# A change to a kernel

A Trainium2 kernel in raw Bass for eight cores. Each change is traced through the code before it is run; then its result is given, and at the end why.

## The inputs

From the reference program:

~~~python
D_MODEL = 2048
BATCH = 4
SEQ = 2048
DEPTH = 2
BRANCH_WIDTH = 1024
N_BRANCH = 3
CONV_A_WIDTH = 3
POOL_WINDOWS = (2, 4, 8, 16)
N_POOL_GROUPS = len(POOL_WINDOWS)
POOL_GROUP_WIDTH = BRANCH_WIDTH // N_POOL_GROUPS
CONV_C_WIDTH = 31
PLE_DIM = 256
RMS_EPS = 1e-6
LN_EPS = 1e-5
N_BRANCH_SLICES = 9
IN_COLS = N_BRANCH_SLICES * BRANCH_WIDTH + N_BRANCH * D_MODEL
kernel_name = "hybrid_conv_pool_conformer_gated_merge"
def setup_inputs(seed: int = 0) -> dict:
    key = jax.random.key(seed)
    ks = jax.random.split(key, 16)
    f32 = jnp.float32
    d, e = D_MODEL, BRANCH_WIDTH
    nrm = lambda k, shape, scale: jax.random.normal(k, shape, f32) * scale
    return {
        "x": nrm(ks[0], (BATCH, SEQ, d), 1.0),
        "p": nrm(ks[1], (DEPTH, BATCH, SEQ, PLE_DIM), 1.0),
        "norm_g": 1.0 + nrm(ks[2], (DEPTH, d), 0.05),
        "w_in": nrm(ks[3], (DEPTH, d, IN_COLS), d ** -0.5),
        "conv_a_w": nrm(ks[4], (DEPTH, CONV_A_WIDTH, e), CONV_A_WIDTH ** -0.5),
        "pool_w": nrm(ks[5], (DEPTH, N_POOL_GROUPS, POOL_GROUP_WIDTH, POOL_GROUP_WIDTH), POOL_GROUP_WIDTH ** -0.5),
        "pool_scale": 1.0 + nrm(ks[6], (DEPTH, e), 0.1),
        "conv_c_w": nrm(ks[7], (DEPTH, CONV_C_WIDTH, e), CONV_C_WIDTH ** -0.5),
        "conv_c_b": nrm(ks[8], (DEPTH, e), 0.02),
        "ln_c_g": 1.0 + nrm(ks[9], (DEPTH, e), 0.05),
        "ln_c_b": nrm(ks[10], (DEPTH, e), 0.02),
        "w_branch_out": nrm(ks[11], (DEPTH, N_BRANCH, e, d), e ** -0.5),
        "w_o": nrm(ks[12], (DEPTH, d, d), d ** -0.5),
        "w_ple_gate": nrm(ks[13], (DEPTH, d, d), d ** -0.5),
        "w_ple_proj": nrm(ks[14], (DEPTH, PLE_DIM, d), PLE_DIM ** -0.5),
        "final_norm_g": 1.0 + nrm(ks[15], (d,), 0.05),
    }
~~~

## The kernel

This version passes the check below. Parts that the changes do not touch are left out, as marked.

~~~python
from contextlib import ExitStack
from collections import deque
import numpy as np
import concourse.bass as bass
import concourse.mybir as mybir
from concourse.bass_utils import run_bass_kernel_spmd
F32 = mybir.dt.float32
BF16 = mybir.dt.bfloat16
AF = mybir.ActivationFunctionType
ALU = mybir.AluOpType
D = 2048
E = 1024
SEQ = 2048
BATCH = 4
DEPTH = 2
PLE = 256
IN_COLS = 15360
HALO = 62
TOK = 1024
TL = TOK + HALO
NCORES = 8
RMS_EPS = 1e-6
LN_EPS = 1e-5
NPAR = 48 + 2 * 304 + 2
C_RMS_EPS = 48 + 2 * 304
ENGS = ("pe", "act", "dve", "pool", "sp")
# ... lines 27 to 44 left out
class Sched:
# ... lines 46 to 49 left out
    def _add_dep(self, op, dep):
# ... lines 51 to 55 left out
        if not dep.is_dma:
            dep.signal = True
    def op(self, eng, meth, kw=None, reads=(), writes=(), dma_sem=None):
        o = Op(eng, meth, kw)
        if dma_sem is not None:
            o.is_dma = True
            o.dsem = dma_sem
            self.dma_counts[dma_sem] = self.dma_counts.get(dma_sem, 0) + 16
            o.dcount = self.dma_counts[dma_sem]
        for r in reads:
            self._add_dep(o, r.writer)
        for w in writes:
            self._add_dep(o, w.writer)
            for rd in w.readers.values():
                self._add_dep(o, rd)
        for w in writes:
            w.writer = o
            w.readers = {}
        for r in reads:
            r.readers[id(o) if o.is_dma else o.eng] = o
        self.ops[eng].append(o)
        return o
# ... lines 78 to 131 left out
        self.lo, self.n, self.nt = lo, n, nt
R_L = [
# ... lines 134 to 137 left out
R_POOL = [Rng(15, 357, 3), Rng(45, 347, 3)]
R_FINAL = Rng(62, 512, 2)
def _par_base(l):
    return 48 + l * 304
def build_program(depth_run=DEPTH):
    nc = bass.Bass("TRN2", target_bir_lowering=False)
    xT = nc.dram_tensor("xT", [D, TL], F32, kind="ExternalInput").ap()
    pT = nc.dram_tensor("pT", [DEPTH, PLE, TL], F32, kind="ExternalInput").ap()
    par_d = nc.dram_tensor("par", [128, NPAR], F32, kind="ExternalInput").ap()
    icnt_d = nc.dram_tensor("icnt", [128, 64], F32, kind="ExternalInput").ap()
    w_in = nc.dram_tensor("w_in", [DEPTH, D, IN_COLS], F32, kind="ExternalInput").ap()
    pool_w = nc.dram_tensor("pool_w", [DEPTH, 4, 256, 256], F32, kind="ExternalInput").ap()
    w_bo = nc.dram_tensor("w_branch_out", [DEPTH, 3, E, D], F32, kind="ExternalInput").ap()
    w_o = nc.dram_tensor("w_o", [DEPTH, D, D], F32, kind="ExternalInput").ap()
    w_pg = nc.dram_tensor("w_ple_gate", [DEPTH, D, D], F32, kind="ExternalInput").ap()
    w_pp = nc.dram_tensor("w_ple_proj", [DEPTH, PLE, D], F32, kind="ExternalInput").ap()
    h_keep = nc.dram_tensor("h_keep", [6 * 128, TL], F32, kind="Internal").ap()
    outT = nc.dram_tensor("outT", [D, TOK], F32, kind="ExternalOutput").ap()
    S = Sched(nc)
    dma_names = ["x0", "x1", "x2", "x3", "x4", "x5", "x6", "x7", "x8", "x9", "x10", "x11", "icnt", "w0", "w1", "w2", "w3", "par", "p", "hw0", "hw1", "hw2", "hw3", "hw4", "hw5", "hr0", "hr1", "hr2", "hr3", "hr4", "hr5", "ring0", "ring1", "side0", "side1", ] + ["late0", "late1", "lates0", "lates1"] + [f"out{i}" for i in range(24)]
    def ACT(out, in_, func, reads, writes, **kw):
        S.op("act", "activation", dict(out=out, in_=in_, func=func, **kw), reads, writes)
    def TT(out, in0, in1, op, reads, writes):
        S.op("dve", "tensor_tensor", dict(out=out, in0=in0, in1=in1, op=op), reads, writes)
    def TS(out, in0, s1, s2, op0, op1, reads, writes):
        kw = dict(out=out, in0=in0, scalar1=s1, scalar2=s2, op0=op0)
        if op1 is not None:
            kw["op1"] = op1
        S.op("dve", "tensor_scalar", kw, reads, writes)
    def STT(out, in0, scalar, in1, op0, op1, reads, writes):
        S.op("dve", "scalar_tensor_tensor", dict(out=out, in0=in0, scalar=scalar, in1=in1, op0=op0, op1=op1), reads, writes)
    def RECIP(out, in_, reads, writes):
        S.op("dve", "reciprocal", dict(out=out, in_=in_), reads, writes)
    def MM(out, lhsT, rhs, start, stop, reads, writes):
        S.op("pe", "matmul", dict(out=out, lhsT=lhsT, rhs=rhs, start=start, stop=stop), reads, writes)
    def DMA(eng, out, in_, reads, writes, sem):
        S.op(eng, "dma_start", dict(out=out, in_=in_), reads, writes, dma_sem=sem)
    with ExitStack() as es:
        ec = es.enter_context
        h = ec(nc.sbuf_tensor("h", [128, 16, TL], F32))
        xn = ec(nc.sbuf_tensor("xn", [128, 16, TL], BF16))
        acc = ec(nc.sbuf_tensor("acc", [128, 16, TL], BF16))
        yb = ec(nc.sbuf_tensor("yb", [128, 8, TL], BF16))
        ring = ec(nc.sbuf_tensor("ring", [128, 2, 16, 256], BF16))
        side = ec(nc.sbuf_tensor("side", [128, 2, 2, 256], BF16))
        pTs = ec(nc.sbuf_tensor("pTs", [128, 2, TL], BF16))
        par = ec(nc.sbuf_tensor("par_s", [128, NPAR], F32))
        icnt = ec(nc.sbuf_tensor("icnt_s", [128, 64], F32))
        ones = ec(nc.sbuf_tensor("ones_s", [128, 128], BF16))
        tmp16 = ec(nc.sbuf_tensor("tmp16", [128, 16], F32))
        Tt = ec(nc.sbuf_tensor("Tt", [128, 6, TL], F32))
        psa = ec(nc.psum_tensor("psa", [128, 8, 512], F32))
        s_pe, s_act, s_dve, s_pool, s_sp = [ec(nc.semaphore(n)) for n in ("s_pe", "s_act", "s_dve", "s_pool", "s_sp")]
        dlist = [ec(nc.semaphore(f"d{i}")) for i in range(len(dma_names))]
        dsems = dict(zip(dma_names, dlist))
        r_bank = [Res(f"bank{i}") for i in range(8)]
        r_h = [[Res(f"h{k}a"), Res(f"h{k}b")] for k in range(16)]
        r_keep = [Res(f"keep{k}") for k in range(6)]
        r_xn = [Res(f"xn{k}") for k in range(16)]
        r_acc = [Res(f"acc{k}") for k in range(16)]
        r_yb = [Res(f"yb{k}") for k in range(8)]
        r_ring = [Res("ring0"), Res("ring1")]
        r_side = [Res("side0"), Res("side1")]
        r_p = Res("p")
        r_par = Res("par")
        r_icnt = Res("icnt")
        r_ones = Res("ones")
        r_tmp16 = Res("tmp16")
        r_Ta = [Res(f"T{i}a") for i in range(6)]
# ... lines 207 to 209 left out
        def bg(n):
            for _ in range(min(n, len(bgq))):
                bgq.popleft()()
        def VH(i):
            k = 12 + i // 2
            v = h[:, k, :].bitcast(BF16)
            return v[:, (i % 2) * TL:(i % 2 + 1) * TL], [r_h[k][i % 2]]
        def TF(i):
            return Tt[:, i, :], [r_Ta[i], r_Tb[i]]
        def TB(i, half):
            v = Tt[:, i, :].bitcast(BF16)
            return v[:, half * TL:(half + 1) * TL], [r_Ta[i] if half == 0 else r_Tb[i]]
        def v3(ap2d, R):
            return ap2d[:, R.lo:TL].rearrange("p (j n) -> p j n", n=R.n)
        class PGrp:
            def __init__(self, base, nt):
                self.base, self.nt = base, nt
                self.res = r_bank[base:base + nt]
        def pv(g, R):
            return psa[:, g.base:g.base + R.nt, 0:R.n]
        def pcol(c):
            return par[:, c:c + 1]
        state = {"pg": 0, "ring": 0, "side": 0, "reserved": set()}
        def next_pg(nt):
            b = state["pg"]
            for _ in range(8):
                if b + nt > 8:
                    b = 0
                if not (set(range(b, b + nt)) & state["reserved"]):
                    break
                b += nt
            assert b + nt <= 8 and not (set(range(b, b + nt)) & state["reserved"])
            state["pg"] = b + nt
            return PGrp(b, nt)
        def load_main(src2d, kch):
            s = state["ring"]
            state["ring"] ^= 1
            DMA("pool", ring[:, s, 0:kch, :], src2d.rearrange("(k p) c -> p k c", p=128), [], [r_ring[s]], f"ring{s}")
            return s
        def load_main512(src2d):
            s = state["ring"]
            state["ring"] ^= 1
            dst = ring[:, s, :, :].rearrange("p (k a) c -> p k (a c)", a=2)
            DMA("pool", dst, src2d.rearrange("(k p) c -> p k c", p=128), [], [r_ring[s]], f"ring{s}")
            return s
        def load_side(src2d):
            s = state["side"]
            state["side"] ^= 1
            DMA("pool", side[:, s, :, :], src2d.rearrange("(k p) c -> p k c", p=128), [], [r_side[s]], f"side{s}")
            return s
        def mm_group(steps, R, at=None):
            g = next_pg(R.nt)
            ns = len(steps)
            for i, (lhsT, rhs2d, shift, reads) in enumerate(steps):
                if at is not None and i in at:
                    at[i]()
                for tt in range(R.nt):
                    lo = R.lo + tt * R.n + shift
                    MM(psa[:, g.base + tt, 0:R.n], lhsT, rhs2d[:, lo:lo + R.n], (i == 0), (i == ns - 1), reads, g.res)
            return g
        def proj_steps(slot, coff, src, r_src):
            return [(ring[:, slot, k, coff:coff + 128], src[:, k, :], 0, [r_ring[slot], r_src[k]]) for k in range(16)]
        r_x = [[Res(f"x{t}_{i4}") for i4 in range(4)] for t in range(3)]
        r_w0 = [Res(f"w0_{i}") for i in range(4)]
        XT = [(t * 362, t * 362 + 362) for t in range(3)]
        stage = [v.rearrange("p a t -> p (a t)").bitcast(F32)[:, 0:4096].rearrange("p (k c) -> p k c", c=256)
                 for v in (yb[:, :, :], xn[:, 8:16, :])]
        def stage_load(s):
            src = w_in[0][:, 7 * E + s * 256: 7 * E + s * 256 + 256].rearrange("(k p) c -> p k c", p=128)
            for i in range(2):
                DMA("sp", stage[s][:, 8 * i:8 * i + 8, :], src[:, 8 * i:8 * i + 8, :], [], [r_w0[2 * s + i]], f"w{2 * s + i}")
        def x_load(t):
            lo, hi = XT[t]
            for i4 in range(4):
                DMA("sp", h[:, 4 * i4:4 * i4 + 4, lo:hi],
                    xT[512 * i4:512 * i4 + 512, lo:hi].rearrange("(k p) t -> p k t", p=128), [], [r_x[t][i4]], f"x{t * 4 + i4}")
        def stage_cast(s, i, eng):
            dst, src = ring[:, s, 8 * i:8 * i + 8, :], stage[s][:, 8 * i:8 * i + 8, :]
            reads = [r_w0[2 * s + i]] + (r_yb if s == 0 else r_xn[8:16])
            if eng == "act":
                ACT(dst, src, AF.Copy, reads, [r_ring[s]])
            else:
                S.op(eng, "tensor_copy", dict(out=dst, in_=src), reads, [r_ring[s]])
        DMA("sp", par[:, :], par_d, [], [r_par], "par")
        stage_load(0)
        x_load(0)
        stage_load(1)
        x_load(1)
        x_load(2)
        DMA("sp", icnt[:, :], icnt_d, [], [r_icnt], "icnt")
        stage_cast(0, 0, "dve")
        stage_cast(0, 1, "act")
        stage_cast(1, 0, "pool")
        stage_cast(1, 1, "pool")
        S.op("dve", "memset", dict(ap=ones[:, :], constant=1.0), [], [r_ones])
        def rms_sq(k, R):
            if k % 2 == 0:
                sq, r_sq = TB(5, (k // 2) % 2)
                ACT(sq[:, R.lo:TL], h[:, k, R.lo:TL], AF.Square, r_h[k], r_sq)
            else:
                sq, r_sq = TB(4, (k // 2) % 2)
                TT(sq[:, R.lo:TL], h[:, k, R.lo:TL], h[:, k, R.lo:TL], ALU.mult, r_h[k], r_sq)
            return sq, r_sq
# ... lines 313 to 327 left out
        def sq_split(R):
            ssum, r_ss = TF(4)
            hi, r_hi = TB(5, 0)
            lo, r_lo = TB(5, 1)
            ACT(hi[:, R.lo:TL], ssum[:, R.lo:TL], AF.Copy, r_ss, r_hi)
            TT(lo[:, R.lo:TL], ssum[:, R.lo:TL], hi[:, R.lo:TL], ALU.subtract, r_ss + r_hi, r_lo)
            return [(hi, r_hi), (lo, r_lo)]
# ... lines 335 to 339 left out
        def rms_stats(R):
# ... lines 341 to 343 left out
            return rms_finish(g, R)
        def norm_col(l, k):
            return pcol(l * 16 + k)
        def first_gates(l, slots):
            rs, r_rs = TF(4)
            r_rst = [Res(f"rs{t}") for t in range(3)]
            r_xgt = [[Res(f"xg{t}_{k}") for k in range(16)] for t in range(3)]
            r_sgt = [Res(f"sg{c}") for c in range(4)]
            sqv = [v[:, 0:1448].rearrange("p (k n) -> p k n", k=4) for v in
                   (Tt[:, 5, :].bitcast(BF16), pTs[:, :, :].rearrange("p a t -> p (a t)"), Tt[:, 3, :].bitcast(BF16))]
            r_sqv = [r_Ta[5], r_p, r_Ta[3]]
            def w(c, k):
                return ring[:, slots[c // 2], k, (c % 2) * 128:(c % 2) * 128 + 128], [r_ring[slots[c // 2]]]
            def gate_mm(c, t, k, bank):
                lo, hi = XT[t]
                lhsT, r_w = w(c, k)
                MM(psa[:, bank, 0:362], lhsT, acc[:, k, lo:hi], (k == 0), (k == 15), r_w + [r_xgt[t][k], r_acc[k]], [r_bank[bank]])
            def gate_raw(c, t, bank):
                lo, hi = XT[t]
                sg, r_sg = TF(c)
                TT(sg[:, lo:hi], psa[:, bank, 0:362], rs[:, lo:hi], ALU.mult, [r_bank[bank], r_rst[t]] + r_rs, r_sg if c == 3 else [r_sgt[c]])
            def gate_sig(c):
                sg, r_sg = TF(c)
                ACT(sg, sg, AF.Sigmoid, [r_sgt[c]] if c < 3 else r_sg, r_sg)
            def xn_part(t, ks):
                lo, hi = XT[t]
                for k in ks:
                    STT(xn[:, k, lo:hi], h[:, k, lo:hi], norm_col(l, k), rs[:, lo:hi], ALU.mult, ALU.mult,
                        [r_x[t][k // 4], r_par, r_rst[t], r_ring[1]] + r_rs + r_h[k], [r_xn[k]] if t == 2 else [])
            for t, (lo, hi) in enumerate(XT):
                base = 3 * (t % 2)
                sb = 6 + t % 2
                for i4 in range(4):
                    q = (t * 4 + i4) % 3
                    ACT(sqv[q], h[:, 4 * i4:4 * i4 + 4, lo:hi], AF.Square,
                        [r_x[t][i4]] + [r for k in range(4 * i4, 4 * i4 + 4) for r in r_h[k]], [r_sqv[q]])
                    for k in range(4 * i4, 4 * i4 + 4):
                        xg, src, reads = acc[:, k, lo:hi], h[:, k, lo:hi], [r_x[t][i4], r_par] + r_h[k]
                        if k % 4 == 3:
                            ACT(xg, src, AF.Copy, reads, [r_xgt[t][k]], scale=norm_col(l, k))
                        else:
                            TS(xg, src, norm_col(l, k), None, ALU.mult, None, reads, [r_xgt[t][k]])
                        for c in range(2):
                            gate_mm(c, t, k, base + c)
                    for k in range(4 * i4, 4 * i4 + 4):
                        MM(psa[:, sb, 0:362], ones[:, :], sqv[q][:, k % 4, :], (k == 0), (k == 15), [r_ones, r_sqv[q]], [r_bank[sb]])
                    if t:
                        xn_part(t - 1, range(4 * i4, 4 * i4 + 4))
                ACT(rs[:, lo:hi], psa[:, sb, 0:362], AF.Ln, [r_bank[sb], r_par], [r_rst[t]], scale=1.0 / D, bias=pcol(C_RMS_EPS))
                ACT(rs[:, lo:hi], rs[:, lo:hi], AF.Exp, [r_rst[t]], [r_rst[t]], scale=-0.5)
                for k in range(16):
                    gate_mm(2, t, k, base + 2)
                for c in range(3):
                    gate_raw(c, t, base + c)
            for t in range(3):
                for k in range(16):
                    gate_mm(3, t, k, 3 + t)
            xn_part(2, range(16))
            for t in range(3):
                gate_raw(3, t, 3 + t)
            for c in range(4):
                gate_sig(c)
            state["pg"] = 0
        def next_gates(l, slots):
            R = R_L[l][0]
            rs, r_rs = TF(5)
            parts = [r_Ta[5], r_Tb[5]]
            bank = [6, 7, 6]
            def stat(t):
                lo = R.lo + t * R.n
                steps = state["sq_steps"]
                for i, (v, r_v) in enumerate(steps):
                    MM(psa[:, bank[t], 0:R.n], ones[:, :], v[:, lo:lo + R.n], (i == 0), (i == len(steps) - 1), [r_ones] + r_v, [r_bank[bank[t]]])
# ... lines 417 to 449 left out
        for l in range(depth_run):
            R_in, R_out = R_L[l]
            PB = _par_base(l)
            wl = w_in[l]
            LO = R_out.lo
            gate_slots = [0, 1] if l == 0 else [load_main(wl[:, 7 * E + j * 256: 7 * E + j * 256 + 256], 16) for j in range(2)]
            (first_gates if l == 0 else next_gates)(l, gate_slots)
            def merge_branch(b):
                for q in range(4):
                    sgs = []
                    for hpair in range(2):
                        d0c = q * 4 + hpair * 2
                        c0 = 9216 + b * 2048 + d0c * 128
                        slot = load_main(wl[:, c0:c0 + 256], 16)
                        for jj in range(2):
                            g = mm_group(proj_steps(slot, jj * 128, xn, r_xn), R_out)
                            sg, r_sg = TF(hpair * 2 + jj)
                            ACT(v3(sg, R_out), pv(g, R_out), AF.Sigmoid, g.res, r_sg)
                            sgs.append((sg, r_sg))
                            bg(3)
                    slot = load_main512(w_bo[l, b][:, q * 512:(q + 1) * 512])
                    wv = ring[:, slot, :, :].rearrange("p (k a) c -> p k (a c)", a=2)
                    for jj in range(4):
                        d = q * 4 + jj
                        steps = [(wv[:, k, jj * 128:(jj + 1) * 128], yb[:, k, :], 0, [r_ring[slot], r_yb[k]]) for k in range(8)]
                        g = mm_group(steps, R_out)
                        sg, r_sg = sgs[jj]
                        if b == 0:
                            TT(v3(acc[:, d, :], R_out), pv(g, R_out), v3(sg, R_out), ALU.mult, g.res + r_sg, [r_acc[d]])
                        else:
                            t, r_t = TF(4 + (jj % 2))
                            TT(v3(t, R_out), pv(g, R_out), v3(sg, R_out), ALU.mult, g.res + r_sg, r_t)
                            TT(acc[:, d, LO:TL], acc[:, d, LO:TL], t[:, LO:TL], ALU.add, [r_acc[d]] + r_t, [r_acc[d]])
                        bg(1)
# ... lines 484 to 494 left out
            for j in range(4):
                u = [2 * j, 2 * j + 1]
                SG = [TF(u[0] % 4), TF(u[1] % 4)]
                if j >= 2:
                    slot = load_main(wl[:, 7 * E + u[0] * 128: 7 * E + u[0] * 128 + 256], 16)
                    for i in range(2):
                        g = mm_group(proj_steps(slot, i * 128, xn, r_xn), R_in)
                        ACT(v3(SG[i][0], R_in), pv(g, R_in), AF.Sigmoid, g.res, SG[i][1])
                        bg(4)
                slot = load_main(wl[:, 6 * E + u[0] * 128: 6 * E + u[0] * 128 + 256], 16)
                for i in range(2):
                    g = mm_group(proj_steps(slot, i * 128, xn, r_xn), R_in)
                    Vi, r_Vi = VH(u[i])
                    TT(v3(Vi, R_in), pv(g, R_in), v3(SG[i][0], R_in), ALU.mult, g.res + SG[i][1], r_Vi)
# ... lines 509 to 511 left out
            for j in range(4):
                u = [2 * j, 2 * j + 1]
                RA = R_CONV3[l]
                tA = [TF(0), TF(1)]
                cv = [TF(2), TF(3)]
                slot = load_main(wl[:, 0 * E + u[0] * 128: 0 * E + u[0] * 128 + 256], 16)
                for i in range(2):
                    g = mm_group(proj_steps(slot, i * 128, xn, r_xn), RA)
                    ACT(v3(tA[i][0], RA), pv(g, RA), AF.Copy, g.res, tA[i][1])
                    bg(3)
                slot = load_main(wl[:, 2 * E + u[0] * 128: 2 * E + u[0] * 128 + 256], 16)
                for i in range(2):
                    g = mm_group(proj_steps(slot, i * 128, xn, r_xn), RA)
                    cx, r_cx = tA[i]
                    co, r_co = cv[i]
# ... lines 527 to 529 left out
                    for sh in (1, 2):
                        STT(co[:, LO:TL], cx[:, LO - sh:TL - sh], pcol(wc + 2 - sh), co[:, LO:TL], ALU.mult, ALU.add,
                            r_cx + r_co + [r_par], r_co)
                    bg(1)
                slot = load_main(wl[:, 1 * E + u[0] * 128: 1 * E + u[0] * 128 + 256], 16)
                for i in range(2):
                    g = mm_group(proj_steps(slot, i * 128, xn, r_xn), R_out)
                    co, r_co = cv[i]
                    TT(v3(co, R_out), pv(g, R_out), v3(co, R_out), ALU.mult, g.res + r_co, r_co)
                    bg(3)
                slot = load_main(wl[:, 3 * E + u[0] * 128: 3 * E + u[0] * 128 + 256], 16)
                for i in range(2):
                    g = mm_group(proj_steps(slot, i * 128, xn, r_xn), R_out)
                    sz, r_sz = tA[i]
                    co, r_co = cv[i]
# ... lines 545 to 548 left out
            for j in range(4):
                u = [2 * j, 2 * j + 1]
                wlen = 2 ** (j + 1)
                RP = R_POOL[l]
                U = [TF(0), TF(1)]
                XY = [TF(2), TF(3)]
                P = [TB(4, 0), TB(4, 1)]
                slot = load_main(wl[:, 4 * E + u[0] * 128: 4 * E + u[0] * 128 + 256], 16)
                for i in range(2):
                    g = mm_group(proj_steps(slot, i * 128, xn, r_xn), RP)
                    Ui, r_Ui = U[i]
                    ACT(v3(Ui, RP), pv(g, RP), AF.Copy, g.res, r_Ui)
# ... lines 561 to 573 left out
                    Pi, r_Pi = P[i]
                    STT(Pi[:, LO:TL], src[:, LO:TL], 1.0 / wlen, Ui[:, LO:TL], ALU.mult, ALU.subtract, r_src + r_Ui, r_Pi)
                    TT(tmp16[:, :], src[:, HALO:HALO + 16], icnt[:, j * 16:(j + 1) * 16], ALU.mult, r_src + [r_icnt], [r_tmp16])
                    TT(Pi[:, HALO:HALO + 16], tmp16[:, :], Ui[:, HALO:HALO + 16], ALU.subtract, [r_tmp16] + r_Ui, r_Pi)
                slot = load_main(wl[:, 5 * E + u[0] * 128: 5 * E + u[0] * 128 + 256], 16)
                for i in range(2):
                    g = mm_group(proj_steps(slot, i * 128, xn, r_xn), R_out)
                    ACT(v3(U[i][0], R_out), pv(g, R_out), AF.Silu, g.res, U[i][1])
                    bg(3)
# ... lines 583 to 589 left out
            def cz_proj(jj, i):
                g = mm_group(proj_steps(cz_slot[jj], i * 128, xn, r_xn), R_out)
                Z, r_Z = TF(i)
                ACT(v3(Z, R_out), pv(g, R_out), AF.Silu, g.res, r_Z)
                return 2 * jj + i, Z, r_Z
            def cz_norm(ui, Z, r_Z):
                a, r_a = TF(2)
                s, r_s = TF(5)
                Vi, r_Vi = VH(ui)
                TT(a[:, LO:TL], Vi[:, LO:TL], mu[:, LO:TL], ALU.subtract, r_Vi + r_mu, r_a)
                TT(a[:, LO:TL], a[:, LO:TL], rstd[:, LO:TL], ALU.mult, r_a + r_rstd, r_a)
                ACT(s[:, LO:TL], a[:, LO:TL], AF.Silu, r_a + [r_par], r_s, bias=pcol(PB + 48 + ui), scale=pcol(PB + 40 + ui))
                TT(yb[:, ui, LO:TL], s[:, LO:TL], Z[:, LO:TL], ALU.mult, r_s + r_Z, [r_yb[ui]])
            bg(len(bgq))
            cz_slot = {0: load_main(wl[:, 8 * E: 8 * E + 256], 16)}
            pre = [cz_proj(0, 0), cz_proj(0, 1)]
            steps = [(ones[:, :], VH(k)[0], 0, [r_ones] + VH(k)[1]) for k in range(8)]
            g1 = mm_group(steps, R_out)
            mu, r_mu = TF(3)
# ... lines 609 to 629 left out
            for o in pre:
                cz_norm(*o)
            for j in range(1, 4):
                cz_slot[j] = load_main(wl[:, 8 * E + 2 * j * 128: 8 * E + 2 * j * 128 + 256], 16)
                for i in range(2):
                    cz_norm(*cz_proj(j, i))
            for k in range(10, 16):
                if l == 0:
                    DMA("sp", h[:, k, :], xT[k * 128:(k + 1) * 128, :], [], r_h[k], f"hr{k - 10}")
                else:
                    DMA("sp", h[:, k, :], h_keep[(k - 10) * 128:(k - 9) * 128, :], [r_keep[k - 10]], r_h[k], f"hr{k - 10}")
            merge_branch(2)
            for q in range(8):
                slot = load_main(w_o[l][:, q * 256:(q + 1) * 256], 16)
                for i in range(2):
                    oc = q * 2 + i
                    g = mm_group(proj_steps(slot, i * 128, acc, r_acc), R_out)
                    TT(v3(h[:, oc, :], R_out), pv(g, R_out), v3(h[:, oc, :], R_out), ALU.add, g.res + r_h[oc], r_h[oc])
                    ACT(xn[:, oc, LO:TL], h[:, oc, LO:TL], AF.Copy, r_h[oc], [r_xn[oc]])
# ... lines 649 to 651 left out
            def load_late(i):
                accf = acc[:, :, :].rearrange("p a t -> p (a t)")
                for base, size, rows, w, held, name in ((2 * TL, 4096, r_acc[2:10], w_pg, late, "late"), (10 * TL, 512, r_acc[10:12], w_pp, late_side, "lates")):
                    ws = accf[:, base + i * size:base + (i + 1) * size].rearrange("p (k c) -> p k c", c=256)
                    r_w = Res(f"{name}{i}")
                    DMA("pool", ws, w[l][:, (6 + i) * 256:(7 + i) * 256].rearrange("(k p) c -> p k c", p=128), [], [r_w] + rows, f"{name}{i}")
                    held.append((ws, r_w))
            for q in range(4 if last else 8):
                if last and q == 3:
                    load_late(0)
                slot = load_main(w_pg[l][:, q * 256:(q + 1) * 256], 16)
                ss = load_side(w_pp[l][:, q * 256:(q + 1) * 256])
                sgs = []
                for i in range(2):
                    g = mm_group(proj_steps(slot, i * 128, xn, r_xn), R_out)
                    sg, r_sg = TF(i)
                    ACT(v3(sg, R_out), pv(g, R_out), AF.Sigmoid, g.res, r_sg)
# ... lines 669 to 691 left out
        l = depth_run - 1
        load_late(1)
        sq_steps = sq_split(R_FINAL)
        t_slots = [(ring[:, load_main(w_pg[l][:, q * 256:(q + 1) * 256], 16), :, :], r_ring[q % 2]) for q in (4, 5)] + late
        t_sides = [(side[:, load_side(w_pp[l][:, q * 256:(q + 1) * 256]), :, :], r_side[q % 2]) for q in (4, 5)] + late_side
        rs = acc[:, 0:2, :].rearrange("p a t -> p (a t)").bitcast(F32)
        tiles = [(HALO, 512), (HALO + 512, 256), (HALO + 768, 256)]
        r_rst = [Res(f"rst{ti}") for ti in range(3)]
        r_sqt = [[Res(f"sqt{ti}_{j}") for j in range(8)] for ti in range(3)]
        def out_stats(ti):
            lo, n = tiles[ti]
            b = next_pg(1).base
# ... lines 704 to 708 left out
        def out_part(ti, k2):
            lo, n = tiles[ti]
            r_o = [Res(f"o{ti}_{k2}_{i}") for i in range(2)]
            for i in range(2):
                k = 2 * k2 + i
                S.op("dve", "scalar_tensor_tensor",
                     dict(out=h[:, k, lo:lo + n], in0=h[:, k, lo:lo + n], scalar=pcol(32 + k), in1=rs[:, lo:lo + n], op0=ALU.mult, op1=ALU.mult),
                     r_h[k] + [r_par, r_rst[ti]], [r_o[i]])
            r_d = Res(f"d{ti}_{k2}")
            r_out.append(r_d)
            DMA("sp", outT[k2 * 256:(k2 + 1) * 256, lo - HALO:lo - HALO + n].rearrange("(k p) t -> p k t", p=128),
                h[:, 2 * k2:2 * k2 + 2, lo:lo + n], r_o, [r_d], f"out{ti * 8 + k2}")
        for ti, (lo, n) in enumerate(tiles):
# ... lines 722 to 754 left out
def _pack_params(norm_g, conv_a_w, pool_scale, conv_c_w, conv_c_b, ln_c_g, ln_c_b, final_norm_g):
    par = np.zeros((128, NPAR), dtype=np.float32)
    for l in range(DEPTH):
        par[:, l * 16:(l + 1) * 16] = norm_g[l].reshape(16, 128).T
        B = _par_base(l)
        par[:, B:B + 24] = conv_a_w[l].reshape(3, 8, 128).transpose(2, 1, 0).reshape(128, 24)
        par[:, B + 24:B + 32] = pool_scale[l].reshape(8, 128).T
        par[:, B + 32:B + 40] = conv_c_b[l].reshape(8, 128).T
        par[:, B + 40:B + 48] = ln_c_g[l].reshape(8, 128).T
        par[:, B + 48:B + 56] = ln_c_b[l].reshape(8, 128).T
        par[:, B + 56:B + 304] = conv_c_w[l].reshape(31, 8, 128).transpose(2, 1, 0).reshape(128, 248)
    par[:, 32:48] = final_norm_g.reshape(16, 128).T
    par[:, C_RMS_EPS] = RMS_EPS
    par[:, C_RMS_EPS + 1] = LN_EPS
    return par
def _icnt_table(half):
    t = np.zeros((128, 64), dtype=np.float32)
    for g, w in enumerate((2, 4, 8, 16)):
        for i in range(16):
            pos = half * TOK + i
            t[:, g * 16 + i] = np.float32(1.0) / np.float32(min(pos + 1, w))
    return t
_NC_CACHE = {}
def kernel(x, p, norm_g, w_in, conv_a_w, pool_w, pool_scale, conv_c_w, conv_c_b,
           ln_c_g, ln_c_b, w_branch_out, w_o, w_ple_gate, w_ple_proj, final_norm_g):
    f = lambda a: np.ascontiguousarray(np.asarray(a, dtype=np.float32))
    x, p = f(x), f(p)
    w_in, pool_w, w_branch_out, w_o, w_ple_gate, w_ple_proj = map(f, (w_in, pool_w, w_branch_out, w_o, w_ple_gate, w_ple_proj))
    par = _pack_params(*map(f, (norm_g, conv_a_w, pool_scale, conv_c_w, conv_c_b, ln_c_g, ln_c_b, final_norm_g)))
    if "nc" not in _NC_CACHE:
        _NC_CACHE["nc"] = build_program()
    nc = _NC_CACHE["nc"]
    in_maps = []
    for c in range(NCORES):
        b, half = c // 2, c % 2
        xT = np.zeros((D, TL), dtype=np.float32)
        pT = np.zeros((DEPTH, PLE, TL), dtype=np.float32)
        g0 = half * TOK - HALO
        s0 = max(g0, 0)
        xT[:, s0 - g0:] = x[b, s0:half * TOK + TOK, :].T
        for l in range(DEPTH):
            pT[l][:, s0 - g0:] = p[l, b, s0:half * TOK + TOK, :].T
        in_maps.append({
            "xT": xT, "pT": pT, "par": par, "icnt": _icnt_table(half),
            "w_in": w_in, "pool_w": pool_w, "w_branch_out": w_branch_out, "w_o": w_o,
            "w_ple_gate": w_ple_gate, "w_ple_proj": w_ple_proj,
        })
    res = run_bass_kernel_spmd(nc, in_maps, core_ids=list(range(NCORES)))
    out = np.empty((BATCH, SEQ, D), dtype=np.float32)
    for c in range(NCORES):
        b, half = c // 2, c % 2
        out[b, half * TOK:(half + 1) * TOK, :] = res.results[c]["outT"].T
    return out
~~~

## The check

Each version is built for the chip and then run in the instruction-level simulator with its race detector on. The run must end, and the outputs must be finite and agree with the reference within bounds. A version can fail by a data race, a semaphore race, a deadlock, NaN or inf, wrong values, a read of memory that it has not written, or a refusal by the build. The simulator fills memory that was never written with NaN and refuses most reads of bytes that still belong to an earlier tile.

## Change 1, to the kernel above

~~~diff
--- before.py
+++ after.py
@@ -145,12 +145,12 @@
     pT = nc.dram_tensor("pT", [DEPTH, PLE, TL], F32, kind="ExternalInput").ap()
     par_d = nc.dram_tensor("par", [128, NPAR], F32, kind="ExternalInput").ap()
     icnt_d = nc.dram_tensor("icnt", [128, 64], F32, kind="ExternalInput").ap()
-    w_in = nc.dram_tensor("w_in", [DEPTH, D, IN_COLS], F32, kind="ExternalInput").ap()
-    pool_w = nc.dram_tensor("pool_w", [DEPTH, 4, 256, 256], F32, kind="ExternalInput").ap()
-    w_bo = nc.dram_tensor("w_branch_out", [DEPTH, 3, E, D], F32, kind="ExternalInput").ap()
-    w_o = nc.dram_tensor("w_o", [DEPTH, D, D], F32, kind="ExternalInput").ap()
-    w_pg = nc.dram_tensor("w_ple_gate", [DEPTH, D, D], F32, kind="ExternalInput").ap()
-    w_pp = nc.dram_tensor("w_ple_proj", [DEPTH, PLE, D], F32, kind="ExternalInput").ap()
+    w_in = nc.dram_tensor("w_in", [DEPTH, IN_COLS // 256, 128, 4096], F32, kind="ExternalInput").ap()
+    pool_w = nc.dram_tensor("pool_w", [DEPTH, 4, 128, 512], F32, kind="ExternalInput").ap()
+    w_bo = nc.dram_tensor("w_branch_out", [DEPTH, 3, 4, 128, 4096], F32, kind="ExternalInput").ap()
+    w_o = nc.dram_tensor("w_o", [DEPTH, 8, 128, 4096], F32, kind="ExternalInput").ap()
+    w_pg = nc.dram_tensor("w_ple_gate", [DEPTH, 8, 128, 4096], F32, kind="ExternalInput").ap()
+    w_pp = nc.dram_tensor("w_ple_proj", [DEPTH, 8, 128, 512], F32, kind="ExternalInput").ap()
     h_keep = nc.dram_tensor("h_keep", [6 * 128, TL], F32, kind="Internal").ap()
     outT = nc.dram_tensor("outT", [D, TOK], F32, kind="ExternalOutput").ap()
     S = Sched(nc)
@@ -244,18 +244,17 @@
         def load_main(src2d, kch):
             s = state["ring"]
             state["ring"] ^= 1
-            DMA("pool", ring[:, s, 0:kch, :], src2d.rearrange("(k p) c -> p k c", p=128), [], [r_ring[s]], f"ring{s}")
+            DMA("pool", ring[:, s, 0:kch, :], src2d.rearrange("p (k c) -> p k c", c=256), [], [r_ring[s]], f"ring{s}")
             return s
         def load_main512(src2d):
             s = state["ring"]
             state["ring"] ^= 1
-            dst = ring[:, s, :, :].rearrange("p (k a) c -> p k (a c)", a=2)
-            DMA("pool", dst, src2d.rearrange("(k p) c -> p k c", p=128), [], [r_ring[s]], f"ring{s}")
+            DMA("pool", ring[:, s, :, :], src2d.rearrange("p (k c) -> p k c", c=256), [], [r_ring[s]], f"ring{s}")
             return s
         def load_side(src2d):
             s = state["side"]
             state["side"] ^= 1
-            DMA("pool", side[:, s, :, :], src2d.rearrange("(k p) c -> p k c", p=128), [], [r_side[s]], f"side{s}")
+            DMA("pool", side[:, s, :, :], src2d.rearrange("p (k c) -> p k c", c=256), [], [r_side[s]], f"side{s}")
             return s
         def mm_group(steps, R, at=None):
             g = next_pg(R.nt)
@@ -273,11 +272,11 @@
         r_w0 = [Res(f"w0_{i}") for i in range(4)]
         XT = [(t * 362, t * 362 + 362) for t in range(3)]
         stage = [v.rearrange("p a t -> p (a t)").bitcast(F32)[:, 0:4096].rearrange("p (k c) -> p k c", c=256)
-                 for v in (yb[:, :, :], xn[:, 8:16, :])]
+                 for v in (yb[:, :, :],)] * 2
         def stage_load(s):
-            src = w_in[0][:, 7 * E + s * 256: 7 * E + s * 256 + 256].rearrange("(k p) c -> p k c", p=128)
+            src = w_in[0][7 * E // 256 + s].rearrange("p (k c) -> p k c", c=256)
             for i in range(2):
-                DMA("sp", stage[s][:, 8 * i:8 * i + 8, :], src[:, 8 * i:8 * i + 8, :], [], [r_w0[2 * s + i]], f"w{2 * s + i}")
+                DMA("sp", stage[s][:, 8 * i:8 * i + 8, :], src[:, 8 * i:8 * i + 8, :], [], [r_w0[2 * s + i]] + (r_yb if s else []), f"w{2 * s + i}")
         def x_load(t):
             lo, hi = XT[t]
             for i4 in range(4):
@@ -285,7 +284,7 @@
                     xT[512 * i4:512 * i4 + 512, lo:hi].rearrange("(k p) t -> p k t", p=128), [], [r_x[t][i4]], f"x{t * 4 + i4}")
         def stage_cast(s, i, eng):
             dst, src = ring[:, s, 8 * i:8 * i + 8, :], stage[s][:, 8 * i:8 * i + 8, :]
-            reads = [r_w0[2 * s + i]] + (r_yb if s == 0 else r_xn[8:16])
+            reads = [r_w0[2 * s + i]] + r_yb
             if eng == "act":
                 ACT(dst, src, AF.Copy, reads, [r_ring[s]])
             else:
@@ -293,14 +292,12 @@
         DMA("sp", par[:, :], par_d, [], [r_par], "par")
         stage_load(0)
         x_load(0)
+        x_load(1)
         stage_load(1)
-        x_load(1)
         x_load(2)
         DMA("sp", icnt[:, :], icnt_d, [], [r_icnt], "icnt")
         stage_cast(0, 0, "dve")
         stage_cast(0, 1, "act")
-        stage_cast(1, 0, "pool")
-        stage_cast(1, 1, "pool")
         S.op("dve", "memset", dict(ap=ones[:, :], constant=1.0), [], [r_ones])
         def rms_sq(k, R):
             if k % 2 == 0:
@@ -350,8 +347,8 @@
             r_xgt = [[Res(f"xg{t}_{k}") for k in range(16)] for t in range(3)]
             r_sgt = [Res(f"sg{c}") for c in range(4)]
             sqv = [v[:, 0:1448].rearrange("p (k n) -> p k n", k=4) for v in
-                   (Tt[:, 5, :].bitcast(BF16), pTs[:, :, :].rearrange("p a t -> p (a t)"), Tt[:, 3, :].bitcast(BF16))]
-            r_sqv = [r_Ta[5], r_p, r_Ta[3]]
+                   (Tt[:, 5, :].bitcast(BF16), pTs[:, :, :].rearrange("p a t -> p (a t)"))]
+            r_sqv = [r_Ta[5], r_p]
             def w(c, k):
                 return ring[:, slots[c // 2], k, (c % 2) * 128:(c % 2) * 128 + 128], [r_ring[slots[c // 2]]]
             def gate_mm(c, t, k, bank):
@@ -369,38 +366,56 @@
                 lo, hi = XT[t]
                 for k in ks:
                     STT(xn[:, k, lo:hi], h[:, k, lo:hi], norm_col(l, k), rs[:, lo:hi], ALU.mult, ALU.mult,
-                        [r_x[t][k // 4], r_par, r_rst[t], r_ring[1]] + r_rs + r_h[k], [r_xn[k]] if t == 2 else [])
-            for t, (lo, hi) in enumerate(XT):
-                base = 3 * (t % 2)
-                sb = 6 + t % 2
-                for i4 in range(4):
-                    q = (t * 4 + i4) % 3
-                    ACT(sqv[q], h[:, 4 * i4:4 * i4 + 4, lo:hi], AF.Square,
-                        [r_x[t][i4]] + [r for k in range(4 * i4, 4 * i4 + 4) for r in r_h[k]], [r_sqv[q]])
-                    for k in range(4 * i4, 4 * i4 + 4):
-                        xg, src, reads = acc[:, k, lo:hi], h[:, k, lo:hi], [r_x[t][i4], r_par] + r_h[k]
-                        if k % 4 == 3:
-                            ACT(xg, src, AF.Copy, reads, [r_xgt[t][k]], scale=norm_col(l, k))
-                        else:
-                            TS(xg, src, norm_col(l, k), None, ALU.mult, None, reads, [r_xgt[t][k]])
-                        for c in range(2):
-                            gate_mm(c, t, k, base + c)
-                    for k in range(4 * i4, 4 * i4 + 4):
-                        MM(psa[:, sb, 0:362], ones[:, :], sqv[q][:, k % 4, :], (k == 0), (k == 15), [r_ones, r_sqv[q]], [r_bank[sb]])
-                    if t:
-                        xn_part(t - 1, range(4 * i4, 4 * i4 + 4))
+                        [r_x[t][k // 4], r_par, r_rst[t]] + r_rs + r_h[k], [r_xn[k]] if t == 2 else [])
+            def piece(t, i4, banks, sb):
+                lo, hi = XT[t]
+                q = i4 % 2
+                ACT(sqv[q], h[:, 4 * i4:4 * i4 + 4, lo:hi], AF.Square,
+                    [r_x[t][i4]] + [r for k in range(4 * i4, 4 * i4 + 4) for r in r_h[k]], [r_sqv[q]])
+                for k in range(4 * i4, 4 * i4 + 4):
+                    xg, src, reads = acc[:, k, lo:hi], h[:, k, lo:hi], [r_x[t][i4], r_par] + r_h[k]
+                    if k % 2:
+                        ACT(xg, src, AF.Copy, reads, [r_xgt[t][k]], scale=norm_col(l, k))
+                    else:
+                        TS(xg, src, norm_col(l, k), None, ALU.mult, None, reads, [r_xgt[t][k]])
+                    for c in range(2):
+                        gate_mm(c, t, k, banks + c)
+                for k in range(4 * i4, 4 * i4 + 4):
+                    MM(psa[:, sb, 0:362], ones[:, :], sqv[q][:, k % 4, :], (k == 0), (k == 15), [r_ones, r_sqv[q]], [r_bank[sb]])
+            def stat(t, sb):
+                lo, hi = XT[t]
                 ACT(rs[:, lo:hi], psa[:, sb, 0:362], AF.Ln, [r_bank[sb], r_par], [r_rst[t]], scale=1.0 / D, bias=pcol(C_RMS_EPS))
                 ACT(rs[:, lo:hi], rs[:, lo:hi], AF.Exp, [r_rst[t]], [r_rst[t]], scale=-0.5)
-                for k in range(16):
-                    gate_mm(2, t, k, base + 2)
-                for c in range(3):
-                    gate_raw(c, t, base + c)
-            for t in range(3):
-                for k in range(16):
-                    gate_mm(3, t, k, 3 + t)
-            xn_part(2, range(16))
-            for t in range(3):
-                gate_raw(3, t, 3 + t)
+            def late_pair(t, banks):
+                for c in (2, 3):
+                    for k in range(16):
+                        gate_mm(c, t, k, banks + c - 2)
+            for t in range(2):
+                for i4 in range(4):
+                    piece(t, i4, 2 * t, 6 + t)
+                    if t:
+                        xn_part(0, range(4 * i4, 4 * i4 + 4))
+                stat(t, 6 + t)
+                gate_raw(0, t, 2 * t)
+                gate_raw(1, t, 2 * t + 1)
+            stage_cast(1, 0, "pool")
+            stage_cast(1, 1, "pool")
+            late_pair(0, 4)
+            late_pair(1, 0)
+            for i4 in range(4):
+                piece(2, i4, 2, 6)
+                xn_part(1, range(4 * i4, 4 * i4 + 4))
+                if i4 % 2:
+                    for c in (2, 3):
+                        gate_raw(c, i4 // 2, (4, 0)[i4 // 2] + c - 2)
+            stat(2, 6)
+            late_pair(2, 4)
+            gate_raw(0, 2, 2)
+            gate_raw(1, 2, 3)
+            xn_part(2, range(8))
+            gate_raw(2, 2, 4)
+            xn_part(2, range(8, 16))
+            gate_raw(3, 2, 5)
             for c in range(4):
                 gate_sig(c)
             state["pg"] = 0
@@ -452,7 +467,7 @@
             PB = _par_base(l)
             wl = w_in[l]
             LO = R_out.lo
-            gate_slots = [0, 1] if l == 0 else [load_main(wl[:, 7 * E + j * 256: 7 * E + j * 256 + 256], 16) for j in range(2)]
+            gate_slots = [0, 1] if l == 0 else [load_main(wl[(7 * E + j * 256) // 256], 16) for j in range(2)]
             (first_gates if l == 0 else next_gates)(l, gate_slots)
             def merge_branch(b):
                 for q in range(4):
@@ -460,14 +475,14 @@
                     for hpair in range(2):
                         d0c = q * 4 + hpair * 2
                         c0 = 9216 + b * 2048 + d0c * 128
-                        slot = load_main(wl[:, c0:c0 + 256], 16)
+                        slot = load_main(wl[(c0) // 256], 16)
                         for jj in range(2):
                             g = mm_group(proj_steps(slot, jj * 128, xn, r_xn), R_out)
                             sg, r_sg = TF(hpair * 2 + jj)
                             ACT(v3(sg, R_out), pv(g, R_out), AF.Sigmoid, g.res, r_sg)
                             sgs.append((sg, r_sg))
                             bg(3)
-                    slot = load_main512(w_bo[l, b][:, q * 512:(q + 1) * 512])
+                    slot = load_main512(w_bo[l, b, q])
                     wv = ring[:, slot, :, :].rearrange("p (k a) c -> p k (a c)", a=2)
                     for jj in range(4):
                         d = q * 4 + jj
@@ -496,12 +511,12 @@
                 u = [2 * j, 2 * j + 1]
                 SG = [TF(u[0] % 4), TF(u[1] % 4)]
                 if j >= 2:
-                    slot = load_main(wl[:, 7 * E + u[0] * 128: 7 * E + u[0] * 128 + 256], 16)
+                    slot = load_main(wl[(7 * E + u[0] * 128) // 256], 16)
                     for i in range(2):
                         g = mm_group(proj_steps(slot, i * 128, xn, r_xn), R_in)
                         ACT(v3(SG[i][0], R_in), pv(g, R_in), AF.Sigmoid, g.res, SG[i][1])
                         bg(4)
-                slot = load_main(wl[:, 6 * E + u[0] * 128: 6 * E + u[0] * 128 + 256], 16)
+                slot = load_main(wl[(6 * E + u[0] * 128) // 256], 16)
                 for i in range(2):
                     g = mm_group(proj_steps(slot, i * 128, xn, r_xn), R_in)
                     Vi, r_Vi = VH(u[i])
@@ -514,12 +529,12 @@
                 RA = R_CONV3[l]
                 tA = [TF(0), TF(1)]
                 cv = [TF(2), TF(3)]
-                slot = load_main(wl[:, 0 * E + u[0] * 128: 0 * E + u[0] * 128 + 256], 16)
+                slot = load_main(wl[(0 * E + u[0] * 128) // 256], 16)
                 for i in range(2):
                     g = mm_group(proj_steps(slot, i * 128, xn, r_xn), RA)
                     ACT(v3(tA[i][0], RA), pv(g, RA), AF.Copy, g.res, tA[i][1])
                     bg(3)
-                slot = load_main(wl[:, 2 * E + u[0] * 128: 2 * E + u[0] * 128 + 256], 16)
+                slot = load_main(wl[(2 * E + u[0] * 128) // 256], 16)
                 for i in range(2):
                     g = mm_group(proj_steps(slot, i * 128, xn, r_xn), RA)
                     cx, r_cx = tA[i]
@@ -531,13 +546,13 @@
                         STT(co[:, LO:TL], cx[:, LO - sh:TL - sh], pcol(wc + 2 - sh), co[:, LO:TL], ALU.mult, ALU.add,
                             r_cx + r_co + [r_par], r_co)
                     bg(1)
-                slot = load_main(wl[:, 1 * E + u[0] * 128: 1 * E + u[0] * 128 + 256], 16)
+                slot = load_main(wl[(1 * E + u[0] * 128) // 256], 16)
                 for i in range(2):
                     g = mm_group(proj_steps(slot, i * 128, xn, r_xn), R_out)
                     co, r_co = cv[i]
                     TT(v3(co, R_out), pv(g, R_out), v3(co, R_out), ALU.mult, g.res + r_co, r_co)
                     bg(3)
-                slot = load_main(wl[:, 3 * E + u[0] * 128: 3 * E + u[0] * 128 + 256], 16)
+                slot = load_main(wl[(3 * E + u[0] * 128) // 256], 16)
                 for i in range(2):
                     g = mm_group(proj_steps(slot, i * 128, xn, r_xn), R_out)
                     sz, r_sz = tA[i]
@@ -553,7 +568,7 @@
                 U = [TF(0), TF(1)]
                 XY = [TF(2), TF(3)]
                 P = [TB(4, 0), TB(4, 1)]
-                slot = load_main(wl[:, 4 * E + u[0] * 128: 4 * E + u[0] * 128 + 256], 16)
+                slot = load_main(wl[(4 * E + u[0] * 128) // 256], 16)
                 for i in range(2):
                     g = mm_group(proj_steps(slot, i * 128, xn, r_xn), RP)
                     Ui, r_Ui = U[i]
@@ -575,7 +590,7 @@
                     STT(Pi[:, LO:TL], src[:, LO:TL], 1.0 / wlen, Ui[:, LO:TL], ALU.mult, ALU.subtract, r_src + r_Ui, r_Pi)
                     TT(tmp16[:, :], src[:, HALO:HALO + 16], icnt[:, j * 16:(j + 1) * 16], ALU.mult, r_src + [r_icnt], [r_tmp16])
                     TT(Pi[:, HALO:HALO + 16], tmp16[:, :], Ui[:, HALO:HALO + 16], ALU.subtract, [r_tmp16] + r_Ui, r_Pi)
-                slot = load_main(wl[:, 5 * E + u[0] * 128: 5 * E + u[0] * 128 + 256], 16)
+                slot = load_main(wl[(5 * E + u[0] * 128) // 256], 16)
                 for i in range(2):
                     g = mm_group(proj_steps(slot, i * 128, xn, r_xn), R_out)
                     ACT(v3(U[i][0], R_out), pv(g, R_out), AF.Silu, g.res, U[i][1])
@@ -601,7 +616,7 @@
                 ACT(s[:, LO:TL], a[:, LO:TL], AF.Silu, r_a + [r_par], r_s, bias=pcol(PB + 48 + ui), scale=pcol(PB + 40 + ui))
                 TT(yb[:, ui, LO:TL], s[:, LO:TL], Z[:, LO:TL], ALU.mult, r_s + r_Z, [r_yb[ui]])
             bg(len(bgq))
-            cz_slot = {0: load_main(wl[:, 8 * E: 8 * E + 256], 16)}
+            cz_slot = {0: load_main(wl[(8 * E) // 256], 16)}
             pre = [cz_proj(0, 0), cz_proj(0, 1)]
             steps = [(ones[:, :], VH(k)[0], 0, [r_ones] + VH(k)[1]) for k in range(8)]
             g1 = mm_group(steps, R_out)
@@ -630,7 +645,7 @@
             for o in pre:
                 cz_norm(*o)
             for j in range(1, 4):
-                cz_slot[j] = load_main(wl[:, 8 * E + 2 * j * 128: 8 * E + 2 * j * 128 + 256], 16)
+                cz_slot[j] = load_main(wl[(8 * E + 2 * j * 128) // 256], 16)
                 for i in range(2):
                     cz_norm(*cz_proj(j, i))
             for k in range(10, 16):
@@ -640,7 +655,7 @@
                     DMA("sp", h[:, k, :], h_keep[(k - 10) * 128:(k - 9) * 128, :], [r_keep[k - 10]], r_h[k], f"hr{k - 10}")
             merge_branch(2)
             for q in range(8):
-                slot = load_main(w_o[l][:, q * 256:(q + 1) * 256], 16)
+                slot = load_main(w_o[l, q], 16)
                 for i in range(2):
                     oc = q * 2 + i
                     g = mm_group(proj_steps(slot, i * 128, acc, r_acc), R_out)
@@ -654,13 +669,13 @@
                 for base, size, rows, w, held, name in ((2 * TL, 4096, r_acc[2:10], w_pg, late, "late"), (10 * TL, 512, r_acc[10:12], w_pp, late_side, "lates")):
                     ws = accf[:, base + i * size:base + (i + 1) * size].rearrange("p (k c) -> p k c", c=256)
                     r_w = Res(f"{name}{i}")
-                    DMA("pool", ws, w[l][:, (6 + i) * 256:(7 + i) * 256].rearrange("(k p) c -> p k c", p=128), [], [r_w] + rows, f"{name}{i}")
+                    DMA("pool", ws, w[l, 6 + i].rearrange("p (k c) -> p k c", c=256), [], [r_w] + rows, f"{name}{i}")
                     held.append((ws, r_w))
             for q in range(4 if last else 8):
                 if last and q == 3:
                     load_late(0)
-                slot = load_main(w_pg[l][:, q * 256:(q + 1) * 256], 16)
-                ss = load_side(w_pp[l][:, q * 256:(q + 1) * 256])
+                slot = load_main(w_pg[l, q], 16)
+                ss = load_side(w_pp[l, q])
                 sgs = []
                 for i in range(2):
                     g = mm_group(proj_steps(slot, i * 128, xn, r_xn), R_out)
@@ -692,8 +707,12 @@
         l = depth_run - 1
         load_late(1)
         sq_steps = sq_split(R_FINAL)
-        t_slots = [(ring[:, load_main(w_pg[l][:, q * 256:(q + 1) * 256], 16), :, :], r_ring[q % 2]) for q in (4, 5)] + late
-        t_sides = [(side[:, load_side(w_pp[l][:, q * 256:(q + 1) * 256]), :, :], r_side[q % 2]) for q in (4, 5)] + late_side
+        t_slots, t_sides = [], []
+        for q in (4, 5):
+            t_slots.append((ring[:, load_main(w_pg[l, q], 16), :, :], r_ring[q % 2]))
+            t_sides.append((side[:, load_side(w_pp[l, q]), :, :], r_side[q % 2]))
+        t_slots += late
+        t_sides += late_side
         rs = acc[:, 0:2, :].rearrange("p a t -> p (a t)").bitcast(F32)
         tiles = [(HALO, 512), (HALO + 512, 256), (HALO + 768, 256)]
         r_rst = [Res(f"rst{ti}") for ti in range(3)]
@@ -711,9 +730,12 @@
             r_o = [Res(f"o{ti}_{k2}_{i}") for i in range(2)]
             for i in range(2):
                 k = 2 * k2 + i
-                S.op("dve", "scalar_tensor_tensor",
-                     dict(out=h[:, k, lo:lo + n], in0=h[:, k, lo:lo + n], scalar=pcol(32 + k), in1=rs[:, lo:lo + n], op0=ALU.mult, op1=ALU.mult),
-                     r_h[k] + [r_par, r_rst[ti]], [r_o[i]])
+                hk = h[:, k, lo:lo + n]
+                if k % 4 == 1:
+                    ACT(hk, hk, AF.Copy, r_h[k] + [r_par], [r_o[i]], scale=pcol(32 + k))
+                    S.op("pool", "tensor_tensor", dict(out=hk, in0=hk, in1=rs[:, lo:lo + n], op=ALU.mult), [r_rst[ti], r_o[i]], [r_o[i]])
+                else:
+                    STT(hk, hk, pcol(32 + k), rs[:, lo:lo + n], ALU.mult, ALU.mult, r_h[k] + [r_par, r_rst[ti]], [r_o[i]])
             r_d = Res(f"d{ti}_{k2}")
             r_out.append(r_d)
             DMA("sp", outT[k2 * 256:(k2 + 1) * 256, lo - HALO:lo - HALO + n].rearrange("(k p) t -> p k t", p=128),
@@ -774,12 +796,21 @@
             pos = half * TOK + i
             t[:, g * 16 + i] = np.float32(1.0) / np.float32(min(pos + 1, w))
     return t
+def _blocks(w, n):
+    lead, (rows, cols) = w.shape[:-2], w.shape[-2:]
+    m = len(lead)
+    v = w.reshape(lead + (rows // 128, 128, cols // n, n))
+    v = v.transpose(tuple(range(m)) + (m + 2, m + 1, m, m + 3))
+    return np.ascontiguousarray(v.reshape(lead + (cols // n, 128, rows // 128 * n)))
 _NC_CACHE = {}
 def kernel(x, p, norm_g, w_in, conv_a_w, pool_w, pool_scale, conv_c_w, conv_c_b,
            ln_c_g, ln_c_b, w_branch_out, w_o, w_ple_gate, w_ple_proj, final_norm_g):
     f = lambda a: np.ascontiguousarray(np.asarray(a, dtype=np.float32))
     x, p = f(x), f(p)
     w_in, pool_w, w_branch_out, w_o, w_ple_gate, w_ple_proj = map(f, (w_in, pool_w, w_branch_out, w_o, w_ple_gate, w_ple_proj))
+    w_in, pool_w, w_o, w_ple_gate, w_ple_proj = (_blocks(w, 256) for w in (w_in, pool_w, w_o, w_ple_gate, w_ple_proj))
+    w_branch_out = _blocks(w_branch_out, 512)
+    pool_w = pool_w.reshape(DEPTH, 4, 128, 512)
     par = _pack_params(*map(f, (norm_g, conv_a_w, pool_scale, conv_c_w, conv_c_b, ln_c_g, ln_c_b, final_norm_g)))
     if "nc" not in _NC_CACHE:
         _NC_CACHE["nc"] = build_program()
~~~

### Trace

1. The diff, hunk by hunk.
 - DRAM declarations: `w_in`, `pool_w`, `w_bo`, `w_o`, `w_pg`, `w_pp` become blocked, with 128 rows of 4096 or 512 columns per block.
 - `load_main`, `load_main512`, `load_side`: the source view is now `p (k c) -> p k c`.
 - `stage`: both entries now view `yb`; before, entry 1 viewed `xn[:, 8:16, :]`.
 - `stage_load`: takes block 28 + s; for s = 1 it also writes `r_yb`. Semaphores `w0` to `w3`.
 - `stage_cast`: reads `r_yb` for both s.
 - Startup order: `x_load(1)` goes before `stage_load(1)`; the Pool casts of stage 1 move into `first_gates`.
 - `first_gates`: two square buffers instead of three, new functions `piece`, `stat`, `late_pair`, and a new use of banks 0-7.
 - Many call sites: block indices replace column slices.
 - `t_slots` and `t_sides` are filled in a loop, ring and side loads alternating.
 - `out_part`: for `k % 4 == 1`, a ScalarE copy with scale, then a GpSimd multiply.
 - Host: `_blocks` rearranges the weights.

2. Blocked layout. For `w_in`, `_blocks(w, 256)` reshapes [2, 2048, 15360] to (2, 16, 128, 60, 256), and the transpose (m+2, m+1, m, m+3) with m = 1 gives (2, 60, 128, 16, 256), flattened to [2, 60, 128, 4096]. Element [p, k·256 + c] is row k·128 + p, the row the old `(k p) c` view chose. `pool_w`: (2, 4, 1, 128, 512), then reshaped to [2, 4, 128, 512]; as declared. `w_branch_out` with n = 512: 1024/128 · 512 = 4096 columns and 4 blocks. A flat row of 8 × 512 written as 16 × 256 into the ring slot is what `wv`, the `(k a)` view, reads. `w_pp`: 2 · 256 = 512. Layout closes. The call that loads `pool_w` is in left-out lines, so its argument stays open.

3. Indices. `(7 * E) // 256` = 28; in `merge_branch`, c0 = 9216 + b·2048 + d0c·128 with d0c even, so c0/256 is exact: 36 for b = 0, d0c = 0, and (9216 + 4096 + 14·128)/256 = 59 for b = 2, q = 3, hpair = 1. The last block is 59. Closed.

4. Stage bytes. A `yb` partition holds 8 · 1086 · 2 = 17376 bytes; the stage view takes 4096 · 4 = 16384. It fits, but both stages name the same bytes: chunk i = 0 covers bytes 0-8191, chunk i = 1 covers 8192-16383. So stage 1 may land only after the stage 0 casts have read. The question is which line orders that.

5. The trace of `S.op` calls, in order:
 - `stage_load(0)`: i = 0 writes [`r_w0[0]`], sem `w0`; i = 1 writes [`r_w0[1]`], sem `w1`. `(r_yb if s else [])` is empty, so `r_yb` is not recorded.
 - `x_load(0)`, `x_load(1)`: write `r_x[0][*]`, `r_x[1][*]`.
 - `stage_load(1)`: i = 0 writes [`r_w0[2]`] + `r_yb`, sem `w2`; i = 1 writes [`r_w0[3]`] + `r_yb`, sem `w3`.
 - `x_load(2)`, `icnt`.
 - `stage_cast(0, 0, "dve")`, `stage_cast(0, 1, "act")`: read `r_w0[0]` or `r_w0[1]`, plus `r_yb`.

6. Dependencies of the `w2` load. `op` walks `reads` (empty) and `writes`: `self._add_dep(o, w.writer)` and the loop over `w.readers.values()`. At that point `r_w0[2]` has no writer, and every `r_yb[k]` has no writer and no reader: `stage_load(0)` did not name it, and the two stage 0 casts are not yet traced. The load therefore gets no dependency. The `w3` load finds only the `w2` load as writer of `r_yb`. Neither is tied to `w0` or `w1`. Part of `_add_dep` is left out, but it is called with the dependencies just listed, and none of them is a stage 0 load.

7. Does the shared SP queue order them? x loads lie between, but none carries a wait. The Trainium skill's page "DMA: Bandwidth & Descriptors" says that on one engine and queue a later descriptor's completion does not prove that the earlier one has finished writing, and that the order available is the completion semaphore. SP never waits on `w0` before issuing `w2`. So `w0` and `w2` both write bytes 0-8191 of `yb` on all 128 partitions with nothing ordering them. This is a write-write data race.

8. What the stage 0 casts then read. `stage_cast(0, 0)` depends on the `w0` load and, through `r_yb`, on its last writer, the `w3` load, which itself follows `w2`. The casts run after both stage 1 loads have landed. They are ordered against every load, so the cast itself adds no race, but even if DMAs landed in issue order the bytes are block 29, not block 28. Ring slot 0 would hold the weights of gates 2 and 3, and gates c = 0 and 1 would be wrong. That is a second consequence of the same fault.

9. Does the hazard protection come later? The new `+ (r_yb if s else [])` would protect only if the stage 0 casts had been traced before it. They are after it, so the write-after-read edge is never made. Stated as a finding: the order of trace calls defeats the added resource.

10. Remaining places: `first_gates`. Banks: t = 0 pieces use 0, 1 and 6; t = 1 pieces 2, 3 and 7; `late_pair(0, 4)` uses 4, 5; `late_pair(1, 0)` reuses 0, 1 after `gate_raw(0, 0, 0)` and `gate_raw(1, 0, 1)`, which read them as `r_bank`. Pieces of t = 2 use 2, 3 after `gate_raw(0, 1, 2)` and `gate_raw(1, 1, 3)`, and 6 after the `Ln` of `stat(0, 6)`. In that loop i4 = 1 drains 4, 5 for t = 0 and i4 = 3 drains 0, 1 for t = 1; `late_pair(2, 4)` is traced after. Each reuse is a write of `r_bank[...]` with the reader recorded. Closed.

11. Square buffers. q = i4 % 2; each `ACT(sqv[q], ...)` writes `r_sqv[q]`, whose readers are the previous four ones-matmuls. `Tt[3]` is no longer a square buffer, so `gate_raw(3, ...)` meets no leftover there. The Pool casts of stage 1 write `r_ring[1]` before `late_pair(0, 4)` reads it, and dropping `r_ring[1]` from `xn_part` matches stage 1 leaving `xn`. Closed.

12. `out_part`: `hk` is SBUF float32, which GpSimd may access; `ACT` writes `r_o[i]`, the GpSimd multiply reads `r_rst[ti]` and `r_o[i]` and writes `r_o[i]`, and the output DMA reads `r_o`. The edges run ScalarE, GpSimd, DMA. The body of `out_stats` is left out, so the writer of `r_rst` stays unseen; the name is the one the old form read. In the `t_slots` loop, q = 4 and 5 still alternate slots. Nothing found.

13. Weighing. The unordered double write of `yb` by the stage 0 and stage 1 loads arises among the first DMAs, before any compute, and no printed wait separates them. The wrong gate weights in ring slot 0 follow from the same order but would show only at output comparison. The forecast is a data race first, on `yb` between the loads signalling `w0` and `w2`, with wrong values behind it.

Verdict before the run: it fails with a data race (chance of passing: 3 in 100).

### Result

The version failed with a data race.

~~~text
RaceCondition: Single-core race (core 0)
WRITE(yb) without proper synchronization with prior op WRITE(yb) that updates d13 to 16, but this WRITE only waited on d13 >= 0. Both are SDMA packets (numbered per (queue, engine) ring, over the whole run, in the order their producers registered them): prior is packets on HWDGE queue of SP (qSPDynamicHW) engines 0,1,2,3,4,5,6,7,8,9,10,11,12,13,14,15 (#1 on engine 0); current is packets on HWDGE queue of SP (qSPDynamicHW) engines 0,1,2,3,4,5,6,7,8,9,10,11,12,13,14,15 (#11 on engine 0): same ring (engine 0), but no packet from #1 up to (not including) #11 carries DMB or WB, and a bit on the lat [cut]
Prior Instruction I-18408 :  SP DMACopy out=[dt.float32@yb_set:[[4344, 128], [1, 2048]]] in=[dt.float32@w_in_set+14680064:[[4096, 128], [1, 2048]]] queue=qSPDynamicHW mode=Copy oob_is_err=True cce_op=AluOpType.bypass single_packet=False ant_dge_precooked=True  update:S[d13]+=16
Current Instruction I-18418 :  SP DMACopy out=[dt.float32@yb_set:[[4344, 128], [1, 2048]]] in=[dt.float32@w_in_set+15204352:[[4096, 128], [1, 2048]]] queue=qSPDynamicHW mode=Copy oob_is_err=True cce_op=AluOpType.bypass single_packet=False ant_dge_precooked=True  update:S[d15]+=16
~~~

## Trying a fix

Steps 5 to 9 found this fault: I-18408 (offset 14680064, block 28) and I-18418 (offset 15204352, block 29) are chunk 0 of the two stages in yb. The message's d13 and d15 are w0 and w2; its text is cut. The stage 0 casts must be traced before `stage_load(1)`.

~~~diff
--- before.py
+++ after.py
@@ -294,9 +294,9 @@
         x_load(0)
         x_load(1)
+        stage_cast(0, 0, "dve")
+        stage_cast(0, 1, "act")
         stage_load(1)
         x_load(2)
         DMA("sp", icnt[:, :], icnt_d, [], [r_icnt], "icnt")
-        stage_cast(0, 0, "dve")
-        stage_cast(0, 1, "act")
         S.op("dve", "memset", dict(ap=ones[:, :], constant=1.0), [], [r_ones])
         def rms_sq(k, R):
~~~

Both casts become readers of `r_yb`, so the `w2` load waits for them, and they have waited for `w0` and `w1`; `w3` follows `w2`. Ring slot 0 then receives block 28. The casts need only loads already issued ahead of SP's new wait, so no cycle arises, and no count or space changes. Remaining risk lies in later parts that the first failure hid: bank reuse in `first_gates`, the in-place ScalarE copy in `out_part`, and the left-out `pool_w` load. The printed edges there look sound. Chance of passing: 88 in 100.

The patched version passed the check.

The pass confirms that the new trace order closes the reported race and that no other fault shows in the simulator; the patched version was not run on a chip. It cures the fault and keeps all of the change. What it gives up is overlap: SP now holds the stage 1 loads, `x_load(2)` and `icnt` behind both casts. The hunks in `first_gates` and `out_part` were not tested alone.

## Why change 1 failed

The Trainium skill's page "DMA: Bandwidth & Descriptors" gives the rule: a shared ring does not order two writes; the order that a kernel author has is the first one's completion semaphore, waited for directly or through an operation that itself waited for it. Before the change stage 1 lay in `xn[:, 8:16, :]`, so the stages shared no bytes. A chip would be harmed: the order of the writes is not guaranteed, and even in issue order the casts would copy the wrong block (not run).

The trace in hindsight. The forecast was right. `stage_cast(0, 0)` waits for the `w0` and `w3` loads, and through `w3` for `w2`, but not on the semaphore of `w1`. That load fills bytes this cast does not read, so no race follows from it. Steps 5 to 7 decided it, and the message names the pair of step 7. The wrong weights of step 8 were not run; the patched version lacks that fault, because its casts are traced before `r_yb` gets a writer. Step 2 left the `pool_w` call open, step 6 part of `_add_dep`, and step 12 the body of `out_stats`. The message settles the missing wait in step 6, and the pass found no fault in the other two for the simulator.

To carry over. When two staging loads are made to share one buffer, check in trace order that the first load's readers are recorded on the shared resource before the second load is traced; a resource added only to the second load does not hold it back from the first load's bytes if those readers are traced later.
